# A change to a kernel

A Trainium2 kernel in raw Bass. Each change is traced through the code before it is run; then its result is given, and at the end why.

## The inputs

From the reference program:

~~~python
D_MODEL = 1024
BATCH = 1
SEQ = 1024
DEPTH = 2
DEC_BATCH = 8
DEC_SEQ = 8
PAST_LEN = 8192
PAGE_SIZE = 128
N_EVEN = (DEPTH + 1) // 2
N_ODD = DEPTH // 2
HEAD_DIM = 64
SB_HEADS = 8
SB_WIDTH = SB_HEADS * HEAD_DIM
SB_BLOCK = 128
SSM_WIDTH = D_MODEL // 2
SSM_GROUP = 16
SSM_GROUPS = SSM_WIDTH // SSM_GROUP
SSM_STATE = 64
DIL_PATTERNS = ((128, 1), (512, 4), (2048, 16))
DIL_HEADS = 4
DIL_WIDTH = DIL_HEADS * HEAD_DIM
DIL_BLOCK = 128
ML_HEADS = 4
ML_HEAD_DIM = 128
ML_WIDTH = ML_HEADS * ML_HEAD_DIM
ML_CHUNK = 64
D_FF = 4 * D_MODEL
ROPE_THETA = 10000.0
LN_EPS = 1e-5
DN_ALPHA = (2 * DEPTH) ** 0.25
DN_BETA = (8 * DEPTH) ** -0.25
EVEN_IN = 3 * SB_WIDTH + SSM_WIDTH
EVEN_OUT = SB_WIDTH + SSM_WIDTH
ODD_IN = 3 * len(DIL_PATTERNS) * DIL_WIDTH + 4 * ML_WIDTH + 2 * ML_HEADS
ODD_OUT = DIL_WIDTH + ML_WIDTH
kernel_name = "hybrid_sb_s5_dilated_mlstm_step"
~~~

The reference program's inputs, by name, type and shape:

~~~text
x_prompt: float32 [1, 1024, 1024]
x_sample: float32 [8, 8, 1024]
cache_sb_kv: float32 [1, 640, 128, 2, 8, 64]
state_ssm: float32 [1, 8, 2, 32, 64]
cache_dil0_kv: float32 [1, 8, 128, 2, 4, 64]
cache_dil1_kv: float32 [1, 8, 512, 2, 4, 64]
cache_dil2_kv: float32 [1, 8, 2048, 2, 4, 64]
state_mlstm_c: float32 [1, 8, 4, 128, 128]
state_mlstm_n: float32 [1, 8, 4, 128]
state_mlstm_m: float32 [1, 8, 4]
page_table: int32 [8, 64]
w_in_even: float32 [1, 1024, 2048]
w_out_even: float32 [1, 1024, 1024]
sb_bias: float32 [1, 8]
ssm_lambda_re: float32 [1, 32, 64]
ssm_lambda_im: float32 [1, 32, 64]
ssm_log_dt: float32 [1, 32]
ssm_b_re: float32 [1, 32, 64, 16]
ssm_b_im: float32 [1, 32, 64, 16]
ssm_c_re: float32 [1, 32, 16, 64]
ssm_c_im: float32 [1, 32, 16, 64]
ssm_d: float32 [1, 32, 16]
ssm_w_glu: float32 [1, 512, 512]
w_in_odd: float32 [1, 1024, 4360]
w_out_odd: float32 [1, 768, 1024]
mlstm_b_if: float32 [1, 2, 4]
ln_mix_g: float32 [2, 1024]
ln_mix_b: float32 [2, 1024]
ln_ffn_g: float32 [2, 1024]
ln_ffn_b: float32 [2, 1024]
ffn_w1: float32 [2, 1024, 4096]
ffn_w2: float32 [2, 4096, 1024]
~~~

## The kernel

This version passes the check below. Parts that the changes do not touch are left out, as marked.

~~~python
from contextlib import ExitStack
import numpy as np
import concourse.bass as bass
import concourse.mybir as mybir
F32 = mybir.dt.float32
I32 = mybir.dt.int32
F32R = mybir.dt.float32r
ALU = mybir.AluOpType
ACT = mybir.ActivationFunctionType
AX = mybir.AxisListType
P = 128
SEQ = 1024
DB, DS = 8, 8
NSMP = DB * DS
NT = SEQ + NSMP
D = 1024
KD = D // P
TT = 9
# ... lines 19 to 22 left out
SBH, HD = 8, 64
# ... lines 24 to 28 left out
class Kernel:
    def __init__(self, nc, io, ctx):
        self.nc, self.io, self.ctx = nc, io, ctx
        self.x = ctx.enter_context(nc.sbuf_tensor("x", [P, TT, D], F32))
        self.ident = ctx.enter_context(nc.sbuf_tensor("ident", [P, P], F32))
        self.eps = ctx.enter_context(nc.sbuf_tensor("eps", [P, 1], F32))
        self.sems = []
        self.xT = None
    def new_xT(self, name, ctx):
        self.xT = ctx.enter_context(self.nc.sbuf_tensor(name, [P, KD, NT], F32))
    def sem(self, name):
        self.sems.append(self.nc.alloc_semaphore(name))
        return self.sems[-1]
    def next_stage(self):
# ... lines 43 to 48 stand in the diff
                                                       engine=mybir.EngineType.Activation, ins=[], outs=[]))
class Chain:
    def __init__(self, eng, sem, base=0):
        self.eng, self.sem, self.n, self.base = eng, sem, 0, base
# ... lines 53 to 56 left out
def load_inputs(K):
    nc, io = K.nc, K.io
    loaded, const_set = K.sem("in_loaded"), K.sem("in_const")
    with nc.Block() as block:
        @block.sync
        def _(sp):
            for t in range(TT - 1):
                sp.dma_start(K.x[:, t, :], io["x_prompt"][0, t * P:(t + 1) * P, :]).then_inc(loaded, 16)
            sp.dma_start(K.x[0:NSMP, TT - 1, :], io["x_sample"].rearrange("b s d -> (b s) d")).then_inc(loaded, 16)
            sp.dma_start(K.ident[:, :], io["c_ident"]).then_inc(loaded, 16)
            sp.wait_ge(loaded, 16 * (TT + 1))
        @block.vector
# ... lines 69 to 75 stand in the diff
    with ExitStack() as ctx:
        sb = lambda name, shape: ctx.enter_context(nc.sbuf_tensor(f"{tag}_{name}", shape, F32))
        gb = sb("gb", [P, 2, D])
# ... lines 79 to 84 left out
        with nc.Block() as block:
            @block.sync
            def _(sp):
# ... lines 88 to 93 stand in the diff
                        sp.dma_start(outs[t], K.x[0:rows_of(t), t, :]).then_inc(stored, 16)
                    sp.wait_ge(stored, 16 * TT)
            @block.vector
# ... lines 97 to 135 left out
            def _(g):
                if norm:
                    g.wait_ge(gb_loaded, 32)
                    for t in range(TT):
                        r = rows_of(t)
                        g.wait_ge(centred, t + 1)
                        g.tensor_tensor(K.x[0:r, t, :], K.x[0:r, t, :], gb[0:r, 0, :], ALU.mult).then_inc(scaled, 1)
            @block.scalar
            def _(a):
                for t in range(TT + 1):
                    if norm and t < TT:
                        r = rows_of(t)
                        a.wait_ge(agg_ready, t + 1)
                        a.activation(std[0:r, t:t + 1], agg[0:r, t, 1:2], ACT.Sqrt, bias=K.eps[0:r, :]).then_inc(std_ready, 1)
# ... lines 150 to 176 left out
def project_even(K, T):
    nc, io = K.nc, K.io
    w_in = io["w_in_even"][0].rearrange("(k p) n -> p k n", p=P)
    with ExitStack() as ctx:
# ... lines 181 to 183 left out
        w_loaded = [K.sem("pe_w0"), K.sem("pe_w1")]
        done, v_stored = K.sem("pe_done"), K.sem("pe_vst")
# ... lines 186 to 197 left out
        def copy(eng, which, run):
            for i, u in enumerate(units):
                if i % 2 != which:
                    continue
                s, kind, f, n0, nn = u
                eng.wait_ge(done, i + 1)
# ... lines 204 to 211 left out
        with nc.Block() as block:
            @block.sync
            def _(sp):
                for s, (col, _) in enumerate(SLABS[:2]):
                    sp.dma_start(slab[s][:, :, :], w_in[:, :, col:col + 512]).then_inc(w_loaded[s], 16)
                for s in (2, 3):
                    sp.wait_ge(done, last[s - 2])
                    sp.dma_start(slab[s - 2][:, :, :], w_in[:, :, SLABS[s][0]:SLABS[s][0] + 512]).then_inc(w_loaded[s - 2], 16)
# ... lines 220 to 232 left out
            def _(a):
                copy(a, 0, lambda o, i: a.activation(o, i, ACT.Copy).then_inc(copied[0], 1))
            @block.vector
            def _(v):
                copy(v, 1, lambda o, i: v.tensor_copy(o, i).then_inc(copied[1], 1))
            @block.tensor
            def _(pe):
                for i, u in enumerate(units):
                    s, kind, f, n0, nn = u
# ... lines 242 to 261 left out
def stick_prompt(K, T):
    nc, io = K.nc, K.io
    units = [(h, qb) for qb in reversed(range(SEQ // P)) for h in range(SBH)]
    NU = len(units)
    with ExitStack() as ctx:
        sb = lambda name, shape: ctx.enter_context(nc.sbuf_tensor("sp_" + name, shape, F32))
        z, l = (sb(n, [P, 3, SEQ]) for n in ("z", "l"))
        w, wT = (sb(n, [P, 2, SEQ]) for n in ("w", "wT"))
        masks, bias, cap, ones = sb("masks", [P, 2, P]), sb("bias", [P, SBH]), sb("cap", [P, SBH]), sb("ones", [P, 1])
# ... lines 271 to 273 left out
        loaded, ones_set, logits, z_ready, log1p = (K.sem("sp_" + n) for n in ("ld", "ones", "lg", "z", "ln"))
        exp1, dve, summed, arg, pool, weights, turned, wT_ready, out_done, out_copied = (
# ... lines 276 to 279 left out
            def _(sp):
                sp.dma_start(masks[:, 0, :], io["c_strict"]).then_inc(loaded, 16)
                sp.dma_start(masks[:, 1, :], io["c_strict_neg"]).then_inc(loaded, 16)
                sp.dma_start(bias[:, :], io["sb_bias"][0].partition_broadcast(P)).then_inc(loaded, 16)
# ... lines 284 to 360 left out
            def _(g):
                step = Chain(g, pool)
                g.wait_ge(loaded, 48)
                for u in range(NU):
                    ke = (units[u][1] + 1) * P
                    g.wait_ge(summed, u + 1)
                    step(g.tensor_tensor(z[:, u % 3, 0:ke], z[:, u % 3, 0:ke], l[:, u % 3, 0:ke], ALU.subtract))
                    g.tensor_tensor(z[:, u % 3, ke - P:ke], z[:, u % 3, ke - P:ke], masks[:, 1, :], ALU.add).then_inc(arg, 1)
# ... lines 369 to 395 left out
def stick_sample(K, T):
    nc, io = K.nc, K.io
# ... lines 398 to 400 left out
    with ExitStack() as ctx:
        sb = lambda name, shape, dt=F32: ctx.enter_context(nc.sbuf_tensor("ss_" + name, shape, dt))
# ... lines 403 to 408 left out
        bias, cap, ones, carry, carry0 = sb("bias", [P, 1]), sb("cap", [P, 1]), sb("ones", [P, 1]), sb("carry", [P, 1]), sb("carry0", [P, 4])
# ... lines 410 to 593 left out
            def _(g):
                g.sem_inc(S["arg"], 2)
                with g.Fori(0, DB // 2) as i:
                    for s in range(STEPS):
                        g.wait_ge(S["summed"], i * STEPS + s + 1)
                        g.tensor_tensor(z[:, s % 2, :], z[:, s % 2, :], l[:, s % 2, :], ALU.subtract).then_inc(S["arg"], 1)
# ... lines 600 to 609 left out
                a.sem_inc(S["weights"], 2)
# ... lines 611 to 639 left out
SJ = SG * SS // P
# ... lines 641 to 648 left out
def state_space(K, T):
    nc, io = K.nc, K.io
    uT = T["uT"]
    with ExitStack() as ctx:
        sb = lambda name, shape, dt=F32: ctx.enter_context(nc.sbuf_tensor("s5_" + name, shape, dt))
# ... lines 654 to 657 left out
        cT = bpad
        cn = sb("cn", [P, 2, 4, 2, SS])
        E = sb("E", [P, 2, SJ, TC])
# ... lines 661 to 664 left out
        ld, cs, se, pt, pc = (K.sem("s5_" + n) for n in ("ld", "cs", "se", "pt", "pc"))
# ... lines 666 to 686 left out
            def _(a):
                a.wait_ge(ld, 16 * 12)
                a.activation(dt, ldt[:, :], ACT.Exp).then_inc(se, 1)
                a.wait_ge(cs, 1)
                a.activation(mag, lrdt, ACT.Exp).then_inc(se, 1)
                a.wait_ge(cs, 2)
                a.activation(sn, red, ACT.Sin).then_inc(se, 1)
                a.activation(cs_, ab, ACT.Sin).then_inc(se, 1)
# ... lines 695 to 799 left out
        T.update(mag=cf[:, 5, :], bT=bT, cT=cT, E=E, ssm_d=ssm_d, h0=h0)
        state_space_scan(K, T, stt, ctx)
def state_space_scan(K, T, bank, ctx):
    nc, io = K.nc, K.io
    uT, mag, bT, cT, E = T["uT"], T["mag"], T["bT"], T["cT"], T["E"]
# ... lines 805 to 808 left out
    sb = lambda name, shape, dt=F32: ctx.enter_context(nc.sbuf_tensor("sc_" + name, shape, dt))
# ... lines 810 to 817 left out
    outs = sb("outs", [2 * DB, SJ, P])
# ... lines 819 to 837 left out
    with nc.Block() as block:
# ... lines 839 to 881 left out
        def _(v):
# ... lines 883 to 969 left out
            for q in range(4):
                v.wait_ge(tsem, 2 + q)
                v.tensor_copy(outs[:, 4 * q:4 * q + 4, :], (bank[7] if q == 0 else bank[q])[0:2 * DB, :, :]).then_inc(osem, 1)
# ... lines 973 to 1000 left out
        def _(sp):
            sp.wait_ge(osem, 5)
            for r in range(2):
# ... lines 1004 to 1010 stand in the diff
        wg, sq, y = sb("wg", [P, 4, 512]), sb("sq", [P, 4, NT]), sb("y", [P, 4, NT])
        banks = [ctx.enter_context(nc.psum_tensor(f"gp_b{i}", [P, 512], F32)) for i in range(8)]
        ld, xs, gd, sg, gs, done, fin = (K.sem("gp_" + n) for n in ("ld", "xs", "gd", "sg", "gs", "done", "fin"))
        units = [(f, n0, nn) for f in range(4) for n0, nn in N_SLICES]
        with nc.Block() as block:
# ... lines 1016 to 1021 stand in the diff
                for f in range(4):
                    g = K.xT[:, 4 + f, :]
                    step(v.tensor_tensor(sq[:, f, :], g, g, ALU.mult))
# ... lines 1025 to 1030 left out
                for i, (f, n0, nn) in enumerate(units):
                    v.wait_ge(gs, i + 1)
                    v.tensor_tensor(K.xT[:, 4 + f, n0:n0 + nn], y[:, f, n0:n0 + nn], sq[:, f, n0:n0 + nn], ALU.mult).then_inc(fin, 1)
            @block.scalar
            def _(a):
                for f in range(4):
                    a.wait_ge(xs, f + 1)
                    a.activation(sq[:, f, :], sq[:, f, :], ACT.Sigmoid, scale=float(GELU_B)).then_inc(sg, 1)
                a.wait_ge(gd, 4)
                for i, (f, n0, nn) in enumerate(units):
                    a.wait_ge(done, i + 1)
                    a.activation(sq[:, f, n0:n0 + nn], banks[i % 8][:, 0:nn], ACT.Sigmoid).then_inc(gs, 1)
            @block.tensor
            def _(pe):
                pe.wait_ge(ld, 16)
                pe.wait_ge(gd, 4)
                for i, (f, n0, nn) in enumerate(units):
                    if i >= 8:
                        pe.wait_ge(gs, i - 7)
                    for k in range(4):
# ... lines 1051 to 1074 stand in the diff
                        pe.wait_ge(added, u - 7)
                    for k in range(kt):
                        mm = pe.matmul(banks[u % 8][0:r, :], K.xT[:, k, t * P:t * P + r], w[:, k, (u % 2) * 512:(u % 2 + 1) * 512],
                                       start=(k == 0), stop=(k == kt - 1))
                    mm.then_inc(done, 1)
            @block.vector
            def _(v):
                for u in range(2 * TT):
                    t, r, c = u // 2, rows_of(u // 2), (u % 2) * 512
                    if reload and u % 2 == 0:
                        v.wait_ge(x_loaded[t], 16)
                    v.wait_ge(done, u + 1)
                    v.scalar_tensor_tensor(K.x[0:r, t, c:c + 512], K.x[0:r, t, c:c + 512], ALPHA, banks[u % 8][0:r, :],
                                           ALU.mult, ALU.add).then_inc(added, 1)
FC = 256
# ... lines 1090 to 1096 stand in the diff
    KF = FC // P
    UP, DOWN = KF * 3, 2 * TT
    flat = lambda ap: ap.rearrange("p a b -> p (a b)")
# ... lines 1100 to 1113 stand in the diff
        def steps(body, last):
            def run(eng):
                body(0, 0)
# ... lines 1117 to 1126 left out
        with nc.Block() as block:
            @block.sync
            def _(sp):
                def load_w1(i, c):
                    sp.dma_start(raw[:, :].rearrange("p (k n) -> p k n", k=KD), w1d[:, :, bass.ds(i * (2 * FC) + c * FC, FC)]).then_inc(loaded, 16)
# ... lines 1132 to 1138 stand in the diff
                        load_w2(i, c - 1)
                    if not final(i, c):
                        if first(i, c):
# ... lines 1142 to 1144 left out
                        load_w1(i, c + 1)
# ... lines 1146 to 1150 left out
            def _(pe):
                def products(out, pairs):
                    parts = [p for (ah, al), (bh, bl) in pairs for p in ((ah, bh), (ah, bl), (al, bh))]
# ... lines 1154 to 1156 left out
                def go_up(i, c):
                    s = c % 2
                    pe.wait_ge(w1_split, count(i, c, 1, 1))
                    for u in range(UP):
# ... lines 1161 to 1164 left out
                        products(up_b[(c * UP + u) % 4][:, 0:nn],
                                 [((w1h[s][:, k, fs], w1l[s][:, k, fs]), (xH[:, k, ns], xL[:, k, ns])) for k in range(KD)]).then_inc(up, 1)
                def go_down(i, c):
# ... lines 1168 to 1170 left out
                    for u in range(DOWN):
                        ts, cs = slice(u // 2 * P, (u // 2 + 1) * P), slice(u % 2 * 512, (u % 2 + 1) * 512)
                        pe.wait_ge(added, count(i, c, DOWN, u + 1))
# ... lines 1174 to 1182 left out
            def _(a):
                def high_w1(i, c, nth):
                    a.wait_ge(loaded, nth)
                    a.activation(flat(w1h[c % 2][:, :, :]), raw[:, :], ACT.Copy).then_inc(w1_high, 1)
                def high_w2(i, c, nth):
                    a.wait_ge(loaded, nth)
                    a.wait_ge(down, count(i, c, DOWN))
                    a.activation(flat(w2h[:, :, :]), raw[:, :], ACT.Copy).then_inc(w2_high, 1)
                high_w1(0, 0, 16)
                a.wait_ge(padded, 2)
                def body(i, c):
                    if not first(i, c):
                        high_w2(i, c - 1, count(i, c, 32, 16))
                    for u in range(UP + 1):
# ... lines 1197 to 1202 left out
                        if u >= 1:
# ... lines 1204 to 1207 left out
                            a.activation(hh[:, c % 2, f, n0:n0 + nn], h[:, (u - 1) % HSLOTS, 0:nn], ACT.Copy).then_inc(h_high, 1)
# ... lines 1209 to 1212 left out
            def _(g):
                def body(i, c):
                    for u in range(UP):
                        f, (n0, nn) = u // 3, THIRDS[u % 3]
                        g.wait_ge(h_high, count(i, c, UP, u + 1))
                        g.tensor_tensor(hl[:, c % 2, f, n0:n0 + nn], h[:, u % HSLOTS, 0:nn],
                                        hh[:, c % 2, f, n0:n0 + nn].bitcast(F32), ALU.subtract).then_inc(h_split, 1)
                steps(body, None)(g)
            @block.vector
            def _(v):
                v.memset(h[:, 0, 0:P], 0.0).then_inc(scaled, 1)
                v.wait_ge(scaled, 1)
                for part in (hh, hl):
                    v.tensor_copy(part[:, :, :, NT:NTP], h[:, 0, 0:NTP - NT].unsqueeze(1).unsqueeze(1).to_broadcast([P, 2, KF, NTP - NT])).then_inc(padded, 1)
# ... lines 1227 to 1230 left out
                v.sem_inc(added, 4)
                def low_w(high_done, low, high, done, i, c):
                    v.wait_ge(high_done, count(i, c, 1, 1))
                    v.tensor_tensor(flat(low[:, :, :]), raw[:, :], flat(high[:, :, :]).bitcast(F32), ALU.subtract).then_inc(done, 1)
                def add(i, c, units):
                    for u in units:
                        t, r, cs = u // 2, rows_of(u // 2), slice(u % 2 * 512, (u % 2 + 1) * 512)
                        v.wait_ge(down, count(i, c, DOWN, u + 1))
                        if u == 0:
                            v.wait_ge(added, count(i, c, DOWN, 4))
                        v.tensor_tensor(K.x[0:r, t, cs], K.x[0:r, t, cs], dn_b[(c * DOWN + u) % 4][0:r, :], ALU.add).then_inc(added, 1)
# ... lines 1242 to 1260 left out
DILH = 4
DW = DILH * HD
# ... lines 1263 to 1265 left out
def tile_step(g):
    return min(WINDOWS[g][1], SEQ // P)
def tile_tokens(g, t):
# ... lines 1269 to 1283 stand in the diff
        t_b = [ctx.enter_context(nc.psum_tensor(f"{tag}ps_t{i}", [P, 4, P], F32)) for i in range(2)]
# ... lines 1285 to 1290 stand in the diff
                return [(slice(0, NSMP), out_s[:, :, :])]
            first = SEQ - min(window, SEQ)
# ... lines 1293 to 1298 left out
            k_at[t] = k_total[t % 2]
            v_total += 16 * len(stores(t))
# ... lines 1301 to 1307 stand in the diff
                        sp.wait_ge(rotated, t + 1)
                        sp.dma_start(dst[:, 0, :], qk[part, t % 2, DW:2 * DW]).then_inc(k_stored[t % 2], 16)
# ... lines 1310 to 1315 left out
            def _(pe):
                def project(t):
                    r = rows_of(t)
                    for k in range(KD):
                        x = K.xT[:, k, SEQ:NT] if t == TT - 1 else K.xT[:, k, tile_tokens(g, t)]
                        if t >= 2 and k == 0:
                            pe.wait_ge(products, t - 1)
                        mm = pe.matmul(qk_b[t % 2][0:r, :], x, w[:, k, 0:2 * DW], start=(k == 0), stop=(k == KD - 1))
# ... lines 1324 to 1332 stand in the diff
                    pe.wait_ge(rotated, t + 1)
                    if t >= 2:
                        pe.wait_ge(copied, t - 1)
# ... lines 1336 to 1342 stand in the diff
                    if t >= 1:
# ... lines 1344 to 1350 stand in the diff
                    if t >= 2:
                        v.wait_ge(rotated, t - 1)
                    halves = qk_b[t % 2][0:r, :].rearrange("p (h x) -> p h x", x=HD // 2)
                    for n, dst in ((0, a_), (1, b_)):
                        ins = v.tensor_tensor(dst[0:r, t % 2, :].rearrange("p (h x) -> p h x", x=HD // 2), halves,
                                              rope[0:r, t, n, :].unsqueeze(1).to_broadcast([r, 4 * DILH, HD // 2]), ALU.mult)
                    ins.then_inc(products, 1)
            @block.gpsimd
            def _(p):
# ... lines 1360 to 1371 left out
                p.tensor_copy(qs[:, :], qk[0:NSMP, (TT - 1) % 2, 0:DW]).then_inc(q_kept, 1)
                p.wait_ge(q_kept, 1)
            @block.scalar
            def _(a):
                for t in range(TT + 1):
                    if t < TT:
                        a.wait_ge(v_done, t + 1)
                        a.activation(vd[0:rows_of(t), t, :], v_b[t % 2][0:rows_of(t), 0:DW], ACT.Copy).then_inc(v_copied, 1)
                    if t >= 1:
                        r = rows_of(t - 1)
                        a.wait_ge(turned, t)
                        a.activation(qkT[:, :, (t - 1) * P:(t - 1) * P + r], t_b[(t - 1) % 2][:, :, 0:r], ACT.Copy).then_inc(copied, 1)
def dilated_prompt(K, G, g):
    nc, io = K.nc, K.io
# ... lines 1386 to 1388 left out
    before = [tile_tokens(g, t).start >= tile_step(g) for t in range(NTL)]
    with ExitStack() as ctx:
        sb = lambda name, shape: ctx.enter_context(nc.sbuf_tensor(tag + name, shape, F32))
# ... lines 1392 to 1398 left out
        ld, logits, z_ready, m_ready, exps, probs, lse_ready, turned, pT_ready, out_done, o_copied, l_turned, l_copied, dv, lg = (
            K.sem(tag + n) for n in ("ld", "lgt", "z", "m", "e", "p", "lse", "t", "pT", "o", "oc", "lt", "lc", "dv", "lg"))
        with nc.Block() as block:
            @block.sync
            def _(sp):
                sp.dma_start(mask[:, :], io["c_bandmask"][0 if g < 2 else 1]).then_inc(ld, 16)
# ... lines 1405 to 1474 left out
            def _(a):
                load_exp_and_ln(nc)
                for t in range(NTL + 2):
# ... lines 1478 to 1491 left out
                    if t < NTL:
                        lo = P * (0 if before[t] else 1)
                        a.wait_ge(m_ready, t + 1)
                        if t >= 2:
                            a.wait_ge(lse_ready, t - 1)
# ... lines 1497 to 1503 stand in the diff
    window, dil = WINDOWS[g]
    C = min(dil, DS)
# ... lines 1506 to 1508 left out
    scratch = nc.dram_tensor(tag + "q", (NSMP, DW), F32, kind="Internal").ap()
    with ExitStack() as ctx:
        sb = lambda name, shape: ctx.enter_context(nc.sbuf_tensor(tag + name, shape, F32))
        kc, qb, prod = sb("kc", [P, 3, C, DW]), sb("qb", [P, 2, DS * DW]), sb("prod", [P, 2, DS * DW])
# ... lines 1513 to 1523 left out
        ld, q_out, mult, red, pe1, dv, e_, lg, pe2, pc, pe3, oc, fin, pe0 = (
            K.sem(tag + n) for n in ("ld", "qo", "mu", "red", "pe1", "dv", "e", "lg", "pe2", "pc", "pe3", "oc", "fin", "pe0"))
        kl, ql = [K.sem(f"{tag}kl{i}") for i in range(3)], [K.sem(f"{tag}ql{i}") for i in range(2)]
        with nc.Block() as block:
            @block.sync
# ... lines 1529 to 1534 stand in the diff
                        if n - 3 < DB:
                            sp.wait_ge(mult, n - 2)
# ... lines 1537 to 1547 left out
            def _(p):
                for b in range(DB):
                    p.wait_ge(kl[b % 3], 16 * (b // 3 + 1))
                    p.wait_ge(ql[b % 2], 16 * (b // 2 + 1))
                    if b >= 2:
                        p.wait_ge(red, b - 1)
                    q4 = lambda x: x[:, b % 2, :].rearrange("p (a c e) -> p a c e", a=NQ, c=C)
                    p.tensor_tensor(q4(prod), q4(qb), kc[:, b % 3].unsqueeze(1).to_broadcast([P, NQ, C, DW]), ALU.mult).then_inc(mult, 1)
# ... lines 1556 to 1588 left out
            def _(v):
# ... lines 1590 to 1612 left out
                for half in range(2):
                    lo = HD * half
                    v.tensor_tensor(oT[lo:lo + HD, :, SEQ:NT], on[lo:lo + HD, :, :], o_b[lo:lo + HD, :, half, :], ALU.add).then_inc(fin, 1)
            @block.scalar
            def _(a):
# ... lines 1618 to 1628 left out
                a.activation(lseT[:, SEQ:NT], l_b[:, :], ACT.Copy).then_inc(fin, 1)
                a.wait_ge(pe2, 3)
                a.activation(on[:, :, :], on_b[:, :, :], ACT.Copy).then_inc(oc, 1)
def dilated_combine(K, G):
    nc, io = K.nc, K.io
    oT, lse, cT = G["oT"], G["lseT"], G["cT"]
    with ExitStack() as ctx:
        sb = lambda name, shape: ctx.enter_context(nc.sbuf_tensor("dc_" + name, shape, F32))
        mx, sel, t = sb("mx", [DILH, NT]), sb("sel", [DILH, 2, P]), sb("t", [P, 512])
        banks = [ctx.enter_context(nc.psum_tensor(f"dc_b{i}", [P, 512], F32)) for i in range(6)]
        ld, dv, e_, wr, br, us = (K.sem("dc_" + n) for n in ("ld", "dv", "e", "wr", "br", "us"))
# ... lines 1640 to 1642 left out
            def _(sp):
                sp.dma_start(sel[:, :, :], io["c_selpair"]).then_inc(ld, 16)
# ... lines 1645 to 1668 left out
            def _(a):
                a.wait_ge(dv, 5)
                for g in range(3):
                    a.activation(lse[g][:, :], lse[g][:, :], ACT.Exp).then_inc(e_, 1)
            @block.tensor
            def _(pe):
                pe.wait_ge(ld, 16)
                pe.wait_ge(wr, 1)
                for i, (pair, n0, nn) in enumerate(units):
                    if i >= 2:
                        pe.wait_ge(us, i - 1)
                    for g in range(3):
                        mm = pe.matmul(banks[3 * (i % 2) + g][:, 0:nn], sel[:, pair, :], lse[g][:, n0:n0 + nn], start=True, stop=True)
                    mm.then_inc(br, 1)
# ... lines 1683 to 1687 left out
def mlstm_rows(K, G):
    nc, io = K.nc, K.io
    w_in = io["w_in_odd"][0].rearrange("(k p) n -> p k n", p=P)
    Mrow, cols, wold = G["Mrow"], G["cols"], G["wold"]
    with ExitStack() as ctx:
        sb = lambda name, shape: ctx.enter_context(nc.sbuf_tensor("mr_" + name, shape, F32))
        wif, bif, selh = sb("wif", [P, KD, 2, MH]), sb("bif", [MH, 2]), sb("selh", [MH, MH, P])
        reset, x, l, B, g_, d0 = (sb(n, [MH, NT]) for n in ("reset", "x", "l", "B", "g", "d0"))
        gs, before, end_m, ends, one, m_out, wo = (sb(n, [MH, NSMP]) for n in ("gs", "bf", "em", "ends", "one", "mo", "wo"))
        R = sb("R", [P, NT])
        banks = [ctx.enter_context(nc.psum_tensor(f"mr_b{i}", [P, 512], F32)) for i in range(8)]
        ld, pe_s, dv, ac, st = (K.sem("mr_" + n) for n in ("ld", "pe", "dv", "ac", "st"))
# ... lines 1700 to 1704 left out
            def _(sp):
                sp.dma_start(wif[:, :, :, :].rearrange("p k a b -> p k (a b)"), w_in[:, :, MC0 + 3 * MW:MC0 + 3 * MW + 2 * MH]).then_inc(ld, 16)
                with nc.allow_non_contiguous_dma(reason="a few elements"):
                    sp.dma_start(bif[:, :], io["mlstm_b_if"][0].rearrange("a h -> h a"), allow_slow_non_contiguous=True).then_inc(ld, 16)
                    sp.dma_start(before[:, NCK:NE], io["state_mlstm_m"][0].rearrange("b h -> h b"), allow_slow_non_contiguous=True).then_inc(ld, 16)
                    sp.dma_start(reset[:, :], io["c_reset"]).then_inc(ld, 16)
                    sp.dma_start(selh[:, :, :], io["c_selh"]).then_inc(ld, 16)
                    sp.wait_ge(st, 1)
                    sp.dma_start(io["mlstm_m_prompt"][0].rearrange("b h -> h b"), m_out[:, NCK - 1:NCK], allow_slow_non_contiguous=True).then_inc(ld, 16)
                    sp.dma_start(io["mlstm_m_sample"][0].rearrange("b h -> h b"), m_out[:, NCK:NE], allow_slow_non_contiguous=True).then_inc(ld, 16)
                sp.wait_ge(ld, 16 * 7)
# ... lines 1716 to 1790 left out
def mlstm_project(K, G):
    nc, io = K.nc, K.io
    w_in = io["w_in_odd"][0].rearrange("(k p) n -> p k n", p=P)
# ... lines 1794 to 1802 left out
    with ExitStack() as ctx:
        slab = [ctx.enter_context(nc.sbuf_tensor(f"mp_w{i}", [P, KD, MW], F32)) for i in range(2)]
        banks = [ctx.enter_context(nc.psum_tensor(f"mp_b{i}", [P, 512], F32)) for i in range(8)]
        w_loaded, done = [K.sem("mp_w0"), K.sem("mp_w1")], K.sem("mp_done")
# ... lines 1807 to 1818 left out
            def _(sp):
                for s, (_, col) in enumerate(SLABS):
                    if s >= 2:
                        sp.wait_ge(done, last[s - 2])
                    sp.dma_start(slab[s % 2][:, :, :], w_in[:, :, col:col + MW]).then_inc(w_loaded[s % 2], 16)
            @block.gpsimd
            def _(p):
                p.memset(ve[:, :, :, MD:MD + 1], 1.0).then_inc(ones, 1)
                p.wait_ge(ones, 1)
            @block.scalar
            def _(a):
                for i, u in enumerate(units):
                    if which[i] == 0:
                        a.wait_ge(done, i + 1)
                        o, x = target(i)
                        if u[1] == "g":
                            a.activation(o, x, ACT.Sigmoid).then_inc(copied[0], 1)
                        else:
                            a.activation(o, x, ACT.Copy, scale=MD ** -0.5 if u[1] == "kn" else 1.0).then_inc(copied[0], 1)
            @block.vector
            def _(v):
                for i, u in enumerate(units):
                    if which[i] == 1:
                        v.wait_ge(done, i + 1)
                        o, x = target(i)
                        if u[1] == "kn":
                            v.tensor_scalar(o, x, MD ** -0.5, None, ALU.mult).then_inc(copied[1], 1)
                        else:
                            v.tensor_copy(o, x).then_inc(copied[1], 1)
# ... lines 1848 to 1872 left out
def mlstm_prompt(K, G):
    nc, io = K.nc, K.io
# ... lines 1875 to 1878 left out
    with ExitStack() as ctx:
        sb = lambda name, shape: ctx.enter_context(nc.sbuf_tensor("mc_" + name, shape, F32))
# ... lines 1881 to 1888 left out
        ld, sc, ex, er, pr, nd, hr, ht, hc, kwr, ud, cu, dv, fin, c_done, sto, c0 = (
            K.sem("mc_" + n) for n in ("ld", "sc", "ex", "er", "pr", "nd", "hr", "ht", "hc", "kw", "ud", "cu", "dv", "fin", "cd", "sto", "c0"))
        masked = K.sem("mc_masked")
        with nc.Block() as block:
            @block.sync
            def _(sp):
                sp.dma_start(selh[:, :, :], io["c_selh"]).then_inc(ld, 16)
                sp.dma_start(mask[:, :], io["c_mlmask"]).then_inc(ld, 16)
                sp.wait_ge(fin, 2)
                sp.dma_start(io["mlstm_c_prompt"][0, 0].rearrange("h v k -> v h k"), cs[:, :, :]).then_inc(sto, 16)
                sp.dma_start(io["mlstm_n_prompt"][0, 0], ns[:, :]).then_inc(sto, 16)
                sp.wait_ge(sto, 32)
# ... lines 1901 to 1945 left out
            def _(v):
# ... lines 1947 to 1949 left out
                def weights(u):
# ... lines 1951 to 2002 left out
def mlstm_sample(K, G):
    nc, io = K.nc, K.io
    mqT, mkT, kn, ve, og, Mrow, cols, wold = (G[n] for n in ("mqT", "mkT", "kn", "ve", "og", "Mrow", "cols", "wold"))
    W, L = MD + 1, TT - 1
    with ExitStack() as ctx:
        sb = lambda name, shape: ctx.enter_context(nc.sbuf_tensor("ms_" + name, shape, F32))
# ... lines 2009 to 2018 left out
        ld, tin, cin, sc, ms_, ex, pr, nd, ur, hr, ht, hc, pre, dv, to, co, sto, nin, kr, pd = (
            K.sem("ms_" + n) for n in ("ld", "tin", "cin", "sc", "ms", "ex", "pr", "nd", "ur", "hr", "ht", "hc", "pre", "dv",
                                       "to", "co", "sto", "nin", "kr", "pd"))
# ... lines 2022 to 2024 left out
        with nc.Block() as block:
# ... lines 2026 to 2045 left out
            def _(pe):
                pe.wait_ge(ld, 64)
                pe.transpose(h_b[:, 0:DB * MH], nraw[:, :], K.ident[0:DB * MH, 0:DB * MH]).then_inc(nin, 1)
                for h in range(MH):
# ... lines 2050 to 2059 left out
                    pe.matmul(s_b[:, 1, :], selh[:, h, 0:NSMP], Mrow[:, SEQ:NT], start=True, stop=True).then_inc(sc, 1)
# ... lines 2061 to 2106 left out
            def _(a):
# ... lines 2108 to 2110 left out
                for h in range(MH):
# ... lines 2112 to 2119 left out
                    a.activation(e[:, :], e[:, :], ACT.Exp, bias=cols[0:NSMP, L, 0, h:h + 1], scale=-1.0).then_inc(ex, 1)
                    a.wait_ge(ht, h + 1)
                    a.activation(K.xT[:, 2 + h, SEQ:NT], h_b[:, 0:NSMP], ACT.Copy).then_inc(hc, 1)
# ... lines 2123 to 2159 left out
def program(nc, io, stop=None):
    with ExitStack() as ctx:
        K = Kernel(nc, io, ctx)
        load_inputs(K)
        layer = ctx.enter_context(ExitStack())
        K.new_xT("xT0", layer)
        norm_and_turn(K, "t0")
        with ExitStack() as even:
            uT = even.enter_context(nc.sbuf_tensor("uT", [P, 4, NT], F32))
            with ExitStack() as attn:
                T = {"uT": uT}
                T["qTs"] = even.enter_context(nc.sbuf_tensor("qTs", [P, 4, NSMP], F32))
                T["kTs"] = even.enter_context(nc.sbuf_tensor("kTs", [P, 4, NSMP], F32))
                T["vs"] = even.enter_context(nc.sbuf_tensor("vs", [NSMP, 512], F32))
                for n in ("qT", "kT"):
                    T[n] = attn.enter_context(nc.sbuf_tensor(n, [P, 4, NT], F32))
                T["v"] = attn.enter_context(nc.sbuf_tensor("v_sb", [P, TT, 512], F32))
                project_even(K, T)
                if stop == "proj":
                    return
                stick_prompt(K, T)
# ... lines 2181 to 2183 left out
            stick_sample(K, T)
            if stop == "ss":
                debug(K, K.xT[:, :, :])
# ... lines 2187 to 2221 stand in the diff
            return
        with ExitStack() as ml:
            sb = lambda name, shape: ml.enter_context(nc.sbuf_tensor(name, shape, F32))
            G["Mrow"], G["cols"], G["wold"] = sb("Mrow", [MH, NT]), sb("cols", [P, TT, 4, MH]), sb("wold", [P, MH, NE])
            mlstm_rows(K, G)
            G["mqT"], G["mkT"] = sb("mqT", [P, MH, NT]), sb("mkT", [P, MH, NT])
            G["kn"], G["ve"], G["og"] = sb("kn", [P, TT, MW]), sb("ve", [P, TT, MH, MD + 1]), sb("og", [P, TT, MW])
            mlstm_project(K, G)
            K.next_stage()
# ... lines 2231 to 2253 stand in the diff
            v.wait_ge(done, 1)
def debug(K, ap):
    nc = K.nc
    s = K.sem("dbg_s")
    n = int(np.prod(ap.shape[1:]))
    d = nc.dram_tensor("dbg", tuple(ap.shape), F32, kind="ExternalOutput").ap()
    with nc.Block() as block:
        @block.sync
        def _(sp):
            sp.dma_start(d, ap).then_inc(s, 16)
            sp.wait_ge(s, 16)
# ... lines 2265 to 2278 left out
def constants():
# ... lines 2280 to 2291 left out
    rope = np.zeros((3, P, TT, 2, HD // 2), np.float32)
    for g, (_, dil) in enumerate(WINDOWS):
# ... lines 2294 to 2298 left out
        rope[g] = np.stack([np.cos(ang), np.sin(ang)], 1).reshape(TT, P, 2, HD // 2).transpose(1, 0, 2, 3)
# ... lines 2300 to 2304 left out
    for _, dil in WINDOWS:
# ... lines 2306 to 2328 left out
    arrays, io = {}, {}
# ... lines 2330 to 2332 left out
        io[name] = nc.dram_tensor(f"in_{name}", a.shape, _mybir.dt.from_np(a.dtype), kind="ExternalInput").ap()
    for name, a in constants().items():
        arrays[name] = a
        io[name] = nc.dram_tensor(name, a.shape, _mybir.dt.from_np(a.dtype), kind="ExternalInput").ap()
    for name, shape in _OUTS:
        io[name] = nc.dram_tensor(f"out_{name}", shape, _mybir.dt.float32, kind="ExternalOutput").ap()
# ... lines 2339 to 2341 left out
~~~

## The check

Each version is built for the chip and then run in the instruction-level simulator with its race detector on. The run must end, and the outputs must be finite and agree with the reference within bounds. A version can fail by a data race, a semaphore race, a deadlock, NaN or inf, wrong values, a read of memory that it has not written, or a refusal by the build. The simulator fills memory that was never written with NaN and refuses most reads of bytes that still belong to an earlier tile.

## Change 1, to the kernel above

~~~diff
--- before.py
+++ after.py
@@ -43,6 +43,17 @@
         self.nc.clear_and_free_semaphores(self.sems)
         self.sems = []
         self.nc.all_engine_barrier()
+class Ahead:
+    def __init__(self, K, name, shape, source):
+        self.K, self.source, self.ctx = K, source, ExitStack()
+        self.w = self.ctx.enter_context(K.nc.sbuf_tensor(name, shape, F32, side="right"))
+        self.ready = K.nc.alloc_semaphore(name + "_ld")
+    def start(self, sp):
+        w = self.w[:, :, :] if len(self.w.shape) == 3 else self.w[:, :].rearrange("p (k n) -> p k n", n=self.source.shape[-1])
+        sp.dma_start(w, self.source).then_inc(self.ready, 16)
+    def close(self):
+        self.ctx.close()
+        self.K.sems.append(self.ready)
 EXP_AND_LN = 6
 def load_exp_and_ln(nc):
     nc.scalar.add_instruction(mybir.InstLoadActFuncSet(name=nc.get_next_instruction_name(), act_func_set_id=EXP_AND_LN,
@@ -69,7 +80,7 @@
         def _(v):
             v.memset(K.eps[:, :], EPS).then_inc(const_set, 1)
             v.wait_ge(const_set, 1)
-def norm_and_turn(K, tag, gain=None, bias=None, outs=None, parts=None):
+def norm_and_turn(K, tag, gain=None, bias=None, outs=None, parts=None, ahead=None):
     nc = K.nc
     high_part, low = parts or (None, None)
     norm, turn = gain is not None, outs is None
@@ -88,6 +99,8 @@
                 if norm:
                     sp.dma_start(gb[:, 0, :], gain.partition_broadcast(P)).then_inc(gb_loaded, 16)
                     sp.dma_start(gb[:, 1, :], bias.partition_broadcast(P)).then_inc(gb_loaded, 16)
+                if ahead is not None:
+                    ahead.start(sp)
                 if not turn:
                     for t in range(TT):
                         sp.wait_ge(normed, t + 1)
@@ -1004,7 +1017,7 @@
                 sp.dma_start(io["ssm_prompt"][0, 0, r].rearrange("g p -> (g p)").rearrange("(j p) -> j p", p=P), outp[:, r, :]).then_inc(sto, 16)
             sp.dma_start(io["ssm_sample"][0].rearrange("b r g p -> (b r) (g p)"), outs[:, :, :].rearrange("r j p -> r (j p)")).then_inc(sto, 16)
             sp.wait_ge(sto, 48)
-def gate_and_project(K, T):
+def gate_and_project(K, T, ahead):
     nc, io = K.nc, K.io
     with ExitStack() as ctx:
         sb = lambda name, shape: ctx.enter_context(nc.sbuf_tensor("gp_" + name, shape, F32))
@@ -1016,6 +1029,7 @@
             @block.sync
             def _(sp):
                 sp.dma_start(wg[:, :, :], io["ssm_w_glu"][0].rearrange("(k p) n -> p k n", p=P)).then_inc(ld, 16)
+                ahead.start(sp)
             @block.vector
             def _(v):
                 step = Chain(v, K.sem("gp_dv"))
@@ -1051,24 +1065,23 @@
                         mm = pe.matmul(banks[i % 8][:, 0:nn], wg[:, k, f * P:(f + 1) * P], y[:, k, n0:n0 + nn],
                                        start=(k == 0), stop=(k == 3))
                     mm.then_inc(done, 1)
-def project_out(K, tag, w_out, kt, reload):
+def project_out(K, tag, weights, kt, reload):
     nc, io = K.nc, K.io
     with ExitStack() as ctx:
-        w = ctx.enter_context(nc.sbuf_tensor(tag + "_w", [P, kt, D], F32))
+        w = weights.w
         banks = [ctx.enter_context(nc.psum_tensor(f"{tag}_b{i}", [P, 512], F32)) for i in range(8)]
         x_loaded = [K.sem(f"{tag}_x{t}") for t in range(TT)] if reload else None
-        w_loaded, done, added = K.sem(tag + "_wl"), K.sem(tag + "_dn"), K.sem(tag + "_ad")
+        done, added = K.sem(tag + "_dn"), K.sem(tag + "_ad")
         with nc.Block() as block:
             @block.sync
             def _(sp):
-                sp.dma_start(w[:, :, :], w_out.rearrange("(k p) n -> p k n", p=P)).then_inc(w_loaded, 16)
                 if reload:
                     for t in range(TT):
                         src = io["x_prompt"][0, t * P:(t + 1) * P, :] if t < TT - 1 else io["x_sample"].rearrange("b s d -> (b s) d")
                         sp.dma_start(K.x[0:rows_of(t), t, :], src).then_inc(x_loaded[t], 16)
             @block.tensor
             def _(pe):
-                pe.wait_ge(w_loaded, 16)
+                pe.wait_ge(weights.ready, 16)
                 for u in range(2 * TT):
                     t, r = u // 2, rows_of(u // 2)
                     if u >= 8:
@@ -1090,7 +1103,7 @@
 NFC = 4 * D // FC
 NTP = TT * P
 THIRDS = [(0, 364), (364, 364), (728, 360)]
-def feed_forward(K, tag, layer, xH, xL):
+def feed_forward(K, tag, layer, xH, xL, first_w1):
     nc, io = K.nc, K.io
     w1d = io["ffn_w1"][layer].rearrange("(k p) n -> p k n", p=P)
     w2d = io["ffn_w2"][layer].rearrange("(c f p) n -> c p f n", f=FC // P, p=P)
@@ -1100,14 +1113,13 @@
     HSLOTS = 3
     with ExitStack() as ctx:
         sb = lambda name, shape, dt=F32: ctx.enter_context(nc.sbuf_tensor(f"{tag}_{name}", shape, dt))
-        raw = sb("raw", [P, KD * FC])
+        raw, loaded = first_w1.w, first_w1.ready
         w1h, w1l = ([sb(f"{n}_{i}", [P, KD, FC], F32R) for i in range(2)] for n in ("w1h", "w1l"))
         w2h, w2l = (sb(n, [P, KF, D], F32R) for n in ("w2h", "w2l"))
         h = sb("h", [P, HSLOTS, THIRDS[0][1]])
         hh, hl = (sb(n, [P, 2, KF, NTP], F32R) for n in ("hh", "hl"))
         up_b = [ctx.enter_context(nc.psum_tensor(f"{tag}_u{i}", [P, 512], F32)) for i in range(4)]
         dn_b = [ctx.enter_context(nc.psum_tensor(f"{tag}_d{i}", [P, 512], F32)) for i in range(4)]
-        loaded = K.sem(f"{tag}_ld")
         up, relu, squared, h_high, h_split, down, added, scaled, padded = (
             K.sem(f"{tag}_{n}") for n in ("up", "relu", "sq", "hh", "hl", "dn", "add", "scl", "pad"))
         w1_high, w2_high, w1_split, w2_split = (K.sem(f"{tag}_{n}") for n in ("w1h", "w2h", "w1s", "w2s"))
@@ -1132,7 +1144,6 @@
                 def load_w2(i, c):
                     sp.dma_start(raw[:, :].rearrange("p (f n) -> p f n", f=KF),
                                  w2d[bass.ds(i * 2 + c, 1)].rearrange("a p f n -> p (a f) n")).then_inc(loaded, 16)
-                load_w1(0, 0)
                 def body(i, c):
                     if not first(i, c):
                         sp.wait_ge(w1_split, count(i, c, 1, 1))
@@ -1269,15 +1280,15 @@
     step = tile_step(g)
     r, at = t * P // (SEQ // step), t * P % (SEQ // step)
     return slice(at * step + r, (at + P - 1) * step + r + 1, step)
-def dilated_project(K, G, g):
+def dilated_project(K, G, g, weights):
     nc, io = K.nc, K.io
     tag = f"dp{g}_"
-    w_in = io["w_in_odd"][0].rearrange("(k p) n -> p k n", p=P)[:, :, g * 3 * DW:(g + 1) * 3 * DW]
+    w_in = group_columns(io, g)
     qkT, vd, qs = G["qkT"], G["vd"], G["qs"]
     window, dil = WINDOWS[g]
     with ExitStack() as ctx:
         sb = lambda name, shape: ctx.enter_context(nc.sbuf_tensor(tag + name, shape, F32))
-        w, rope = sb("w", [P, KD, 3 * DW]), sb("rope", [P, TT, 2, HD // 2])
+        w, wv, rope = weights.w, sb("wv", [P, KD, DW]), sb("rope", [P, TT, 2, HD // 2])
         a_, b_, qk = sb("a", [P, 2, 2 * DW]), sb("b", [P, 2, 2 * DW]), sb("qk", [P, 2, 2 * DW])
         qk_b = [ctx.enter_context(nc.psum_tensor(f"{tag}ps_q{i}", [P, 512], F32)) for i in range(2)]
         v_b = [ctx.enter_context(nc.psum_tensor(f"{tag}ps_v{i}", [P, 512], F32)) for i in range(2)]
@@ -1285,6 +1296,7 @@
         ld, qk_done, v_done, products, rotated, v_copied, turned, copied, v_stored, q_kept = (
             K.sem(tag + n) for n in ("ld", "qk", "v", "ab", "rot", "vc", "trn", "cp", "vs", "qkp"))
         k_stored = [K.sem(tag + "ks0"), K.sem(tag + "ks1")]
+        v_loaded = K.sem(tag + "vl")
         out_p, out_s = io[f"dil{g}_prompt"][0, 0].rearrange("t c h d -> t c (h d)"), io[f"dil{g}_sample"][0].rearrange("b s c h d -> (b s) c (h d)")
         def stores(t):
             if t == TT - 1:
@@ -1301,7 +1313,7 @@
         with nc.Block() as block:
             @block.sync
             def _(sp):
-                sp.dma_start(w[:, :, :], w_in).then_inc(ld, 16)
+                sp.dma_start(wv[:, :, :], w_in[:, :, 2 * DW:3 * DW]).then_inc(v_loaded, 16)
                 sp.dma_start(rope[:, :, :, :], io["c_rope"][g]).then_inc(ld, 16)
                 for t in range(TT):
                     for part, dst in stores(t):
@@ -1324,9 +1336,11 @@
                     mm.then_inc(qk_done, 1)
                     for k in range(KD):
                         x = K.xT[:, k, SEQ:NT] if t == TT - 1 else K.xT[:, k, tile_tokens(g, t)]
+                        if t == 0 and k == 0:
+                            pe.wait_ge(v_loaded, 16)
                         if t >= 2 and k == 0:
                             pe.wait_ge(v_copied, t - 1)
-                        mm = pe.matmul(v_b[t % 2][0:r, 0:DW], x, w[:, k, 2 * DW:3 * DW], start=(k == 0), stop=(k == KD - 1))
+                        mm = pe.matmul(v_b[t % 2][0:r, 0:DW], x, wv[:, k, :], start=(k == 0), stop=(k == KD - 1))
                     mm.then_inc(v_done, 1)
                 def turn(t):
                     r = rows_of(t)
@@ -1336,7 +1350,7 @@
                     for c in range(4):
                         mm = pe.transpose(t_b[t % 2][:, c, 0:r], qk[0:r, t % 2, c * P:(c + 1) * P], K.ident[0:r, 0:r])
                     mm.then_inc(turned, 1)
-                pe.wait_ge(ld, 32)
+                pe.wait_ge(weights.ready, 16)
                 for t in range(TT + 1):
                     if t < TT:
                         project(t)
@@ -1344,7 +1358,7 @@
                         turn(t - 1)
             @block.vector
             def _(v):
-                v.wait_ge(ld, 32)
+                v.wait_ge(ld, 16)
                 for t in range(TT):
                     r = rows_of(t)
                     v.wait_ge(qk_done, t + 1)
@@ -1497,7 +1511,7 @@
                         for h in range(DILH):
                             ins = a.activation(z[:, t % 2, h, lo:], z[:, t % 2, h, lo:], ACT.Exp, accum_out=l[:, t % 2, h:h + 1])
                         ins.then_inc(exps, 1)
-def dilated_sample(K, G, g):
+def dilated_sample(K, G, g, ahead):
     nc, io = K.nc, K.io
     tag = f"ds{g}_"
     qkT, vd, oT, lseT, qs = G["qkT"], G["vd"], G["oT"][g], G["lseT"][g], G["qs"]
@@ -1529,6 +1543,8 @@
             def _(sp):
                 sp.dma_start(scratch, qs[:, :]).then_inc(q_out, 16)
                 sp.dma_start(mask[:, :], io["c_dmask"][g]).then_inc(ld, 16)
+                if ahead is not None:
+                    ahead.start(sp)
                 for n in range(2 * DB):
                     b, what = n % DB, n // DB
                     if n >= 3:
@@ -2187,35 +2203,43 @@
                 return
             K.next_stage()
             state_space(K, T)
-            gate_and_project(K, T)
+            weights = Ahead(K, "po0_w", [P, 8, D], io["w_out_even"][0].rearrange("(k p) n -> p k n", p=P))
+            gate_and_project(K, T, weights)
             if stop == "s5":
                 debug(K, K.xT[:, :, :])
                 return
-        project_out(K, "po0", io["w_out_even"][0], 8, True)
+        project_out(K, "po0", weights, 8, True)
+        weights.close()
         layer.close()
         with ExitStack() as ffn:
             parts = [ffn.enter_context(nc.sbuf_tensor(f"{n}0", [P, KD, NT], F32R))[:, :, :] for n in ("xH", "xL")]
-            norm_and_turn(K, "n0", io["ln_mix_g"][0], io["ln_mix_b"][0], parts=parts)
-            feed_forward(K, "f0", 0, *parts)
+            w1 = first_w1(K, 0)
+            norm_and_turn(K, "n0", io["ln_mix_g"][0], io["ln_mix_b"][0], parts=parts, ahead=w1)
+            feed_forward(K, "f0", 0, *parts, w1)
+            w1.close()
         layer = ctx.enter_context(ExitStack())
         K.new_xT("xT1", layer)
-        norm_and_turn(K, "n1", io["ln_ffn_g"][0], io["ln_ffn_b"][0])
+        weights = group_weights(K, 0)
+        norm_and_turn(K, "n1", io["ln_ffn_g"][0], io["ln_ffn_b"][0], ahead=weights)
         if stop == "x1":
             debug(K, K.xT[:, :, :])
             return
         K.next_stage()
         odd = ctx.enter_context(ExitStack())
-        G = {"cT": odd.enter_context(nc.sbuf_tensor("cT", [P, 2, NT], F32))}
+        G = {}
         with ExitStack() as dil:
             sb = lambda name, shape: dil.enter_context(nc.sbuf_tensor(name, shape, F32))
             G["oT"] = [sb(f"oT{g}", [P, 2, NT]) for g in range(3)]
             G["lseT"] = [sb(f"lseT{g}", [DILH, NT]) for g in range(3)]
             G["qkT"], G["vd"], G["qs"] = sb("qkT", [P, 4, NT]), sb("vd", [P, TT, DW]), sb("qs", [NSMP, DW])
             for g in range(3):
-                dilated_project(K, G, g)
+                dilated_project(K, G, g, weights)
+                weights.close()
                 dilated_prompt(K, G, g)
-                dilated_sample(K, G, g)
+                weights = group_weights(K, g + 1) if g < 2 else None
+                dilated_sample(K, G, g, weights)
                 K.next_stage()
+            G["cT"] = odd.enter_context(nc.sbuf_tensor("cT", [P, 2, NT], F32, side="right"))
             dilated_combine(K, G)
         if stop == "dil":
             debug(K, G["cT"][:, :, :])
@@ -2231,23 +2255,36 @@
             mlstm_prompt(K, G)
             mlstm_sample(K, G)
         K.next_stage()
-        keep_dilated(K, G)
+        weights = Ahead(K, "po1_w", [P, 6, D], io["w_out_odd"][0].rearrange("(k p) n -> p k n", p=P))
+        keep_dilated(K, G, weights)
         if stop == "ml":
             debug(K, K.xT[:, 0:6, :])
             return
+        project_out(K, "po1", weights, 6, False)
+        weights.close()
         odd.close()
-        project_out(K, "po1", io["w_out_odd"][0], 6, False)
         layer.close()
         with ExitStack() as ffn:
             parts = [ffn.enter_context(nc.sbuf_tensor(f"{n}1", [P, KD, NT], F32R))[:, :, :] for n in ("xH", "xL")]
-            norm_and_turn(K, "n2", io["ln_mix_g"][1], io["ln_mix_b"][1], parts=parts)
-            feed_forward(K, "f1", 1, *parts)
+            w1 = first_w1(K, 1)
+            norm_and_turn(K, "n2", io["ln_mix_g"][1], io["ln_mix_b"][1], parts=parts, ahead=w1)
+            feed_forward(K, "f1", 1, *parts, w1)
+            w1.close()
         outs = [io["y_prompt"][0, t * P:(t + 1) * P, :] for t in range(TT - 1)] + [io["y_sample"].rearrange("b s d -> (b s) d")]
         norm_and_turn(K, "n3", io["ln_ffn_g"][1], io["ln_ffn_b"][1], outs)
-def keep_dilated(K, G):
+def first_w1(K, layer):
+    return Ahead(K, f"w1_{layer}", [P, KD * FC], K.io["ffn_w1"][layer].rearrange("(k p) n -> p k n", p=P)[:, :, 0:FC])
+def group_weights(K, g):
+    return Ahead(K, f"group{g}_w", [P, KD, 2 * DW], group_columns(K.io, g)[:, :, 0:2 * DW])
+def group_columns(io, g):
+    return io["w_in_odd"][0].rearrange("(k p) n -> p k n", p=P)[:, :, g * 3 * DW:(g + 1) * 3 * DW]
+def keep_dilated(K, G, ahead):
     nc = K.nc
     done = K.sem("kd")
     with nc.Block() as block:
+        @block.sync
+        def _(sp):
+            ahead.start(sp)
         @block.vector
         def _(v):
             v.tensor_copy(K.xT[:, 0:2, :], G["cT"][:, :, :]).then_inc(done, 1)
~~~

### Trace

1. Hunks in order.
- New class `Ahead`: a right-side SBUF tensor, a semaphore kept outside `K.sems`, a `start` that issues one DMA, and a `close`.
- `norm_and_turn` takes `ahead` and starts it on sync after the `gb` loads.
- `gate_and_project` starts `ahead` after the `wg` load.
- `project_out` uses `weights.w` and `weights.ready`; `_w` and `_wl` go.
- `feed_forward` takes `raw` and `loaded` from `first_w1`; `load_w1(0, 0)` goes.
- `dilated_project`: w is 512 columns from outside, with new `wv` and `v_loaded`. PE waits on `weights.ready` and `v_loaded`, and vector waits `ld` 16.
- `dilated_sample` starts `ahead`.
- `program`: allocations and closes move, and `cT` goes right, after the three groups.
- New helpers `first_w1`, `group_weights` and `group_columns`; `keep_dilated` gains a sync block.

2. Do the lifetimes nest? Right-side sequence: `po0_w` opens, closes; `w1_0` opens, closes; `group0_w`, `group1_w`, `group2_w` each close before the next opens; `cT` opens; `po1_w` opens; `weights.close()`; `odd.close()` releases `cT`; `w1_1` opens, closes. Each release is of the newest right tensor. On the left, `even`, `layer`, `ffn`, `dil` and `ml` close in their own order. `even` closes while `po0_w` stays open, which is consistent with two independent ends. The right stack nests.

3. `po0_w`. Shape [P, 8, 1024] is 32,768 bytes, and the source `(k p) n -> p k n` gives [128, 8, 1024]. `start` takes the 3-D branch. The tensor is allocated after `state_space` returns and before the `gp_` buffers, so nothing else holds its bytes until close. Space in `gate_and_project`: x 36,864 + ident and eps 516 + xT 34,816 + uT 17,408 + qTs, kTs and vs 4,096 + w 32,768 + wg 8,192 + sq and y 34,816 = 169,476, against about 212,992. It fits.

4. Can the matmul in `project_out` read early? PE does `pe.wait_ge(weights.ready, 16)`. Only one DMA increments that semaphore, by 16. The full count means all data has landed, as the DMA page of the Trainium skill states, so a transfer crossing the block boundary is still ordered for PE. Removed wait: `w_loaded` 16, which had the same role. The x reload keeps its own `x_loaded[t]` waits.

5. First w1 slab. `first_w1` makes a [P, 2048] tensor, 8,192 bytes, the former `raw` size. `start` takes the 2-D branch with n=256, so k=8, matching source [:, :, 0:256]. The old `load_w1(0, 0)` read `bass.ds(0, 256)`: the same bytes. The DMA brings `loaded` to 16 from zero, and ACT's `high_w1(0, 0, 16)` waits for it. Does a later load overlap this one? `load_w2` for the previous slab comes after `sp.wait_ge(w1_split, count(i, c, 1, 1))`. The wait before the first `load_w1(i, c + 1)` stands in lines 1142 to 1144, left out and unaltered. It always had to protect `raw` from that first slab. The totals stay at 16 for the first load and 32 per step thereafter.

6. Space in `feed_forward`: 37,380 + parts 69,632 + raw 8,192 + w1h/w1l 32,768 + w2h/w2l 16,384 + h 4,368 + hh/hl 36,864 = 205,588. The sum equals the old one; `raw` merely changed ends. While n0 runs, only 8,192 is added to x and parts.

7. Semaphore clears. `next_stage` clears `self.sems`. At the call after n1, `group0_w_ld` may still be counting. Is it cleared mid-flight? It came from `K.nc.alloc_semaphore` and joins `K.sems` only in `close`, so it is not in that list. `close` follows `dilated_project`, where PE waited for 16. The clear at the end of g=0 therefore finds a finished DMA. `group1_w_ld` is allocated before that `next_stage`, while the old ids are still owned, so it gets another id. g=1 behaves alike, and for g=2 `weights` is None and nothing starts.

8. `dilated_project` trips.
- PE: `weights.ready` 16, then t=0 Q/K matmuls from `w[:, k, 0:512]`, width 2*DW=512, in bounds. Then `v_loaded` 16 before the first `wv[:, k, :]`, 256 columns.
- t=4 waits `products` 3 and `v_copied` 3; t=8 waits 7 and 7. These are as before.
- PE no longer waits for rope. Does it read rope? No. `turn` reads `qk` after `rotated`, which follows vector's products, and vector holds `ld` 16 for rope.
- `ld` now totals 16. Lines 1310 to 1315 and 1360 to 1371 are left out, so a wait on `ld` there cannot be excluded. The Pool work printed is governed by rotation, and rope's printed reader is vector.

9. Column split: `group_columns` gives 768 columns; the first 512 go to `w` and 512:768 to `wv`. This matches the old `2 * DW:3 * DW` indexing.

10. Space in `dilated_sample`, the tightest growth. Base: x, ident and eps 37,380 + xT 34,816 + oT 26,112 + lseT 13,056 + qkT 17,408 + vd 9,216 + qs 1,024 = 139,012.
- g=2: C=8, kc 24,576, qb and prod 32,768, no ahead: 196,356 plus small buffers. Before, `cT` added 8,704, so the small ones there are at most 7,932 bytes.
- g=1: C=4, kc 12,288, + 32,768 + ahead 16,384 = 200,452, leaving 12,540.
- g=0: kc 3,072, 191,236, leaving 21,756.
The small buffers stand in left-out lines. Unless they grow strongly for smaller C, g=1 fits. A full byte total cannot be formed.

11. Does the `group1_w` DMA hit bytes still in use? Its bytes may have belonged to `group0_w` or to the `dilated_prompt` buffers. Both functions' blocks have ended, and the same crossing already existed for `kc` loads over prompt buffers. Mere repetition is not proof. The support is that PE's matmuls reading `group0_w` are followed by `rotated`, which sync itself waits for in `dilated_project` before it comes to this DMA. The block exit itself is not printed.

12. `cT` on the right: written in `dilated_combine`, read by `keep_dilated`, released only after `project_out`. The old code released it just before. With `po1_w` at 24,576 and no `ml` buffers, room is ample. w_out_odd has 256+512=768 rows, which is 6*128. In `keep_dilated`, sync writes `po1_w` while vector copies `cT` to `K.xT[:, 0:2, :]`; the bytes are disjoint.

13. Operands: only DMAs issued from sync without a cast, and fp32 SBUF matmul operands as before. The semaphore count grows by a couple per stage. Names such as `first_w1` inside `feed_forward` are local parameters, and `first(i, c)` is separate.

14. Weighing: no printed line shows a fault. The riskiest new access is the group-weight DMA in flight across `next_stage`. It is closed by `pe.wait_ge(weights.ready, 16)` together with the semaphore's absence from `K.sems` until `close`. Remaining risks are the unseen small buffers at g=1 and any unseen `ld` wait. The forecast is a pass.

Verdict before the run: it passes the check (chance of passing: 83 in 100).

### Result

The version passed the check.

## Why change 1 passed

A near version was refused by the build:

~~~text
AssertionError: ran out of SBUF while allocating tensor ds0_z (dt.float32[64, 4, 192]); need 3072B, have 2880B (base=201888, top=204768)
  line 2369, in kernel: program(nc, io)
  line 2235, in program: dilated_sample(K, G, g, weights)
  line 1523, in dilated_sample: mask, z, pT, pn = sb("mask", [NSMP, NK]), sb("z", [NSMP, DILH, NK]), sb("pT", [P, DILH, NSMP]), sb("pn", [NSMP, DILH, NSMP])
  line 1520, in <lambda>: sb = lambda name, shape: ctx.enter_context(nc.sbuf_tensor(tag + name, shape, F32))
~~~

From that version to this one (the hunks that bear on the fault; 4 others are left out):

~~~diff
--- before.py
+++ after.py
@@ -1284,9 +1284,10 @@
     nc, io = K.nc, K.io
     tag = f"dp{g}_"
+    w_in = group_columns(io, g)
     qkT, vd, qs = G["qkT"], G["vd"], G["qs"]
     window, dil = WINDOWS[g]
     with ExitStack() as ctx:
         sb = lambda name, shape: ctx.enter_context(nc.sbuf_tensor(tag + name, shape, F32))
-        w, rope = weights.w, sb("rope", [P, TT, 2, HD // 2])
+        w, wv, rope = weights.w, sb("wv", [P, KD, DW]), sb("rope", [P, TT, 2, HD // 2])
         a_, b_, qk = sb("a", [P, 2, 2 * DW]), sb("b", [P, 2, 2 * DW]), sb("qk", [P, 2, 2 * DW])
         qk_b = [ctx.enter_context(nc.psum_tensor(f"{tag}ps_q{i}", [P, 512], F32)) for i in range(2)]
@@ -2222,5 +2227,5 @@
         K.next_stage()
         odd = ctx.enter_context(ExitStack())
-        G = {"cT": odd.enter_context(nc.sbuf_tensor("cT", [P, 2, NT], F32))}
+        G = {}
         with ExitStack() as dil:
             sb = lambda name, shape: dil.enter_context(nc.sbuf_tensor(name, shape, F32))
@@ -2235,4 +2240,5 @@
                 dilated_sample(K, G, g, weights)
                 K.next_stage()
+            G["cT"] = odd.enter_context(nc.sbuf_tensor("cT", [P, 2, NT], F32, side="right"))
             dilated_combine(K, G)
         if stop == "dil":
@@ -2270,6 +2276,7 @@
     return Ahead(K, f"w1_{layer}", [P, KD * FC], K.io["ffn_w1"][layer].rearrange("(k p) n -> p k n", p=P)[:, :, 0:FC])
 def group_weights(K, g):
-    return Ahead(K, f"group{g}_w", [P, KD, 3 * DW],
-                 K.io["w_in_odd"][0].rearrange("(k p) n -> p k n", p=P)[:, :, g * 3 * DW:(g + 1) * 3 * DW])
+    return Ahead(K, f"group{g}_w", [P, KD, 2 * DW], group_columns(K.io, g)[:, :, 0:2 * DW])
+def group_columns(io, g):
+    return io["w_in_odd"][0].rearrange("(k p) n -> p k n", p=P)[:, :, g * 3 * DW:(g + 1) * 3 * DW]
 def keep_dilated(K, G, ahead):
     nc = K.nc
~~~

Among the stages that hold a prefetch buffer, space in `dilated_sample` was the tightest place. There `Ahead` holds the next group's weights beside `kc`, `qb` and `prod`.

The near version held 3 * DW columns: 8 * 768 * 4 = 24,576 bytes. It also kept `cT` (2 * 1088 * 4 = 8,704 bytes) allocated through all three groups. Its build stopped at `ds0_z`, which needed 3,072 bytes and had 2,880, so it was 192 short. That is the message's rule: a tensor must fit between base and top.

Here `group_weights` holds `[P, KD, 2 * DW]`, 16,384 bytes. `G = {}` defers `cT`, now on the right, until after the loop. That frees 8,192 + 8,704 = 16,896 bytes, so `ds0_z` would have 19,776 (derived, not run).

In group 1, `kc` grows by 9,216 bytes, leaving about 10,560 if the unprinted buffers keep their size. The V columns go to `wv`, which lives only inside `dilated_project`, where `pe.wait_ge(v_loaded, 16)` orders their first read. `cT` on the right is released after `weights.close()`, so the right end still nests.

The trace in hindsight. The forecast was right. Step 10 decided it: its sums recount (139,012; 191,236; 200,452; 12,540 left at group 1). Step 14 ranked the DMA across `next_stage` as riskiest, while the near version's failure shows that space was; step 10 had already called it "the tightest growth". Steps 5, 8, 10 and 11 rested partly on left-out lines: the wait before `load_w1(i, c + 1)`, any further wait on `ld`, the small buffers, and the block exit. The pass settles for this check that the buffers fit, that no hidden `ld` wait hangs, and that no race was flagged at the reused bytes. It settles nothing about the chip.

To carry over. When a prefetch buffer is made to live through another stage, total that stage's bytes for every loop variant with the prefetch and all long-lived tensors included. Check also that tensors on the same end are released newest first.
